# A change to a kernel

A Trainium2 kernel in raw Bass. Each change is traced through the code before it is run; then its result is given, and at the end why.

## The inputs

From the reference program:

~~~python
D_MODEL = 1024
BATCH = 1
SEQ = 256
DEPTH = 1
DEC_BATCH = 8
DEC_SEQ = 4
PAST_LEN = 256
PAGE_SIZE = 128
HEAD_DIM = 64
H_A = 8
HKV_A = 1
G_A = H_A // HKV_A
H_IDX = 8
D_IDX = 64
TOPK_A_MAX = 256
H_B = 8
HKV_B = 2
G_B = H_B // HKV_B
MOBA_BLOCK = 256
TOPK_B = 3
D_FF = 2752
ROPE_THETA = 10000.0
EPS = 1e-6
Q_BLOCK = 128
W_QA = H_A * HEAD_DIM
W_KA = HKV_A * HEAD_DIM
W_VA = HKV_A * HEAD_DIM
W_QI = H_IDX * D_IDX
W_KI = D_IDX
W_WI = H_IDX
W_QB = H_B * HEAD_DIM
W_KB = HKV_B * HEAD_DIM
W_VB = HKV_B * HEAD_DIM
N_IN = W_QA + W_KA + W_VA + W_QI + W_KI + W_WI + W_QB + W_KB + W_VB + 2 * D_MODEL
kernel_name = "hybrid_dsa_moba_macaron_step"
_drawn_inputs = setup_inputs
def setup_inputs(seed: int = 0) -> dict:
    key = jax.random.key(seed)
    ks = jax.random.split(key, 32)
    n_pages = PAST_LEN // PAGE_SIZE
    n_used = DEC_BATCH * n_pages
    n_pool = n_used + n_used // 4
    def nrm(k, shape, scale=1.0):
        return jax.random.normal(k, shape, jnp.float32) * scale
    def gain(k, shape):
        return 1.0 + 0.01 * jax.random.normal(k, shape, jnp.float32)
    page_table = jax.random.permutation(ks[7], n_pool)[:n_used].reshape(DEC_BATCH, n_pages).astype(jnp.int32)
    return {
        "x_prompt": nrm(ks[0], (BATCH, SEQ, D_MODEL)),
        "x_sample": nrm(ks[1], (DEC_BATCH, DEC_SEQ, D_MODEL)),
        "cache_k_a": nrm(ks[2], (DEPTH, n_pool, PAGE_SIZE, HKV_A, HEAD_DIM)),
        "cache_v_a": nrm(ks[3], (DEPTH, n_pool, PAGE_SIZE, HKV_A, HEAD_DIM)),
        "cache_kidx_a": nrm(ks[4], (DEPTH, n_pool, PAGE_SIZE, D_IDX)),
        "cache_k_b": nrm(ks[5], (DEPTH, n_pool, PAGE_SIZE, HKV_B, HEAD_DIM)),
        "cache_v_b": nrm(ks[6], (DEPTH, n_pool, PAGE_SIZE, HKV_B, HEAD_DIM)),
        "page_table": page_table,
        "ffn1_norm": gain(ks[8], (DEPTH, D_MODEL)),
        "ffn1_w_in": nrm(ks[9], (DEPTH, D_MODEL, 2 * D_FF), D_MODEL ** -0.5),
        "ffn1_w_out": nrm(ks[10], (DEPTH, D_FF, D_MODEL), D_FF ** -0.5),
        "mix_norm": gain(ks[11], (DEPTH, D_MODEL)),
        "w_in": nrm(ks[12], (DEPTH, D_MODEL, N_IN), D_MODEL ** -0.5),
        "q_norm_a": gain(ks[13], (DEPTH, HEAD_DIM)),
        "k_norm_a": gain(ks[14], (DEPTH, HEAD_DIM)),
        "q_norm_b": gain(ks[15], (DEPTH, HEAD_DIM)),
        "k_norm_b": gain(ks[16], (DEPTH, HEAD_DIM)),
        "gate_bias": nrm(ks[17], (DEPTH, 2 * D_MODEL), 0.01),
        "w_up_a": nrm(ks[18], (DEPTH, H_A * HEAD_DIM, D_MODEL), (H_A * HEAD_DIM) ** -0.5),
        "w_up_b": nrm(ks[19], (DEPTH, H_B * HEAD_DIM, D_MODEL), (H_B * HEAD_DIM) ** -0.5),
        "w_out": nrm(ks[20], (DEPTH, D_MODEL, D_MODEL), D_MODEL ** -0.5),
        "ffn2_norm": gain(ks[21], (DEPTH, D_MODEL)),
        "ffn2_w_in": nrm(ks[22], (DEPTH, D_MODEL, 2 * D_FF), D_MODEL ** -0.5),
        "ffn2_w_out": nrm(ks[23], (DEPTH, D_FF, D_MODEL), D_FF ** -0.5),
    }
def setup_inputs(seed=0):
    import zlib
    import numpy as np
    out = dict(_drawn_inputs(seed))
    spreads = {}
    factors = {'ffn1_norm': 7.722,
     'mix_norm': 4.898,
     'q_norm_a': 52.953,
     'k_norm_a': 32.371,
     'q_norm_b': 56.998,
     'k_norm_b': 22.032,
     'gate_bias': 64.0,
     'ffn2_norm': 42.088}
    for name, (base, spread) in spreads.items():
        noise = np.random.default_rng([zlib.crc32(name.encode()), seed]).standard_normal(out[name].shape)
        drawn = base * np.exp(spread * noise) if base else spread * noise
        out[name] = __import__('jax').numpy.asarray(drawn.astype(out[name].dtype))
    for name, factor in factors.items():
        out[name] = (out[name] * factor).astype(out[name].dtype)
    return out
~~~

## The kernel

This version passes the check below. Parts that the changes do not touch are left out, as marked.

~~~python
from contextlib import ExitStack
import numpy as np
import concourse.bass as bass
from concourse import mybir
F32 = mybir.dt.float32
F32R = mybir.dt.float32r
BF16 = mybir.dt.bfloat16
I32 = mybir.dt.int32
ALU = mybir.AluOpType
ACT = mybir.ActivationFunctionType
AX = mybir.AxisListType.X
P = 128
EPS = 1e-6
ROPE_THETA = 10000.0
NEG = -float(2.0 ** 100)
TAKEN = -3.0e38
TAKEN_LIMIT = -2.0e38
NP_TOK, N_SEQ, N_NEW = 256, 8, 4
NS_TOK = N_SEQ * N_NEW
N = NP_TOK + NS_TOK
PAST = 256
PAGE = 128
NPG = PAST // PAGE
HD = 64
HEADS = 8
TOPK_PROMPT = NP_TOK // 4
TOPK_SAMPLE = (PAST + N_NEW) // 4
NK_S = PAST + NS_TOK
D = 1024
KB = D // P
DFF = 2752
FB = -(-DFF // P)
FTAIL = DFF - (FB - 1) * P
TC = 256
NR, NU = 3, 4
AHEAD = NU
C_ID, C_SWAP, C_BLK, C_ONE = 0, P, 2 * P, 3 * P
C_COS, C_SIN = 4 * P, 4 * P + N
C_CAUSAL = C_SIN + N
C_MASKS = C_CAUSAL + 2 * P
C_EXP = C_MASKS + NK_S
C_EXPT = C_EXP + 2 * P
C_HSEL = C_EXPT + 2 * NS_TOK
C_ALL = C_HSEL + HEADS
def shape_constants():
# ... lines 46 to 48 left out
    pos = np.concatenate([np.arange(NP_TOK), np.tile(PAST + np.arange(N_NEW), N_SEQ)]).astype(np.float32)
    ang = (pos[None, :] * inv[:, None]).astype(np.float32)
    c[:, C_COS:C_COS + N] = np.tile(np.cos(ang), (4, 1))
    c[:, C_SIN:C_SIN + N] = np.tile(np.concatenate([-np.sin(ang), np.sin(ang)]), (2, 1))
# ... lines 53 to 93 left out
    def one(*cols):
        tiles.append([(0, P, 0, KB, a, w, "w_in", 0, s) for a, w, s in cols])
    ffn(1)
    first["P"] = len(tiles), len(units)
# ... lines 98 to 136 left out
U_QI, U_KA, U_KI, U_KB, U_VB, U_VW, U_QB, U_QA, U_GATE, U_END = 0, 4, 5, 6, 7, 8, 9, 13, 17, 33
NORMED = [U_KA, U_KB] + list(range(U_QB, U_QA + 4))
LAST_QUERY = {U_KB: 0, U_QB + 3: 1, U_QA + 3: 2}
ROTATED = [u for u in range(U_GATE) if u not in (U_VB, U_VW)]
GAIN_OF = {U_KA: 41, U_KB: 43} | {u: 42 for u in range(U_QB, U_QB + 4)} | {u: 40 for u in range(U_QA, U_QA + 4)}
GAIN_ROWS = 44
IDX, MOBA, DSA = 0, 1, 2
N_STEPS = 24
STEPS_OF_SLOT = {12 + i: [2 * i, 2 * i + 1] for i in range(4)} | {u: [u - 9] for u in range(17, U_END)}
KEY_SLOTS = {u: (2 * u - 2, 2 * u - 1) for u in range(1, 7)}
TOK_SLOT = 11
ROT_DELAY = 3
CHORE_SLOT, CHORES_PER_SLOT = 18, 3
def step_kind(m):
    kind, a = divmod(m, 8)
    return (kind, 1, a) if a < 4 else (kind, 0, a - 4) if a < 6 else (kind, 2, a - 6)
def step_heads(form, i):
    return (i // 2, [2 * (i % 2), 2 * (i % 2) + 1], 2 * P) if form == 1 else (i, [0, 1, 2, 3], P)
def out_group(m):
    kind, form, i = step_kind(m)
    g = (kind - 1) * 3 + {1: 0, 0: 1, 2: 2}[form]
    return g, i == {1: 3, 0: 1, 2: 1}[form]
def build(nc, a, o):
# ... lines 160 to 168 left out
    with ctx:
        sems = {}
        def sem(name):
            sems[name] = ctx.enter_context(nc.semaphore(name))
            return sems[name]
        here = [-(-nc.sbuf_base // 128) * 128]
        def sb(name, shape, dt=F32, at=None):
            size = int(np.prod(shape[1:])) * (2 if dt == BF16 else 4)
            where = here[0] if at is None else at
            t = nc.alloc_sbuf_tensor_at(name, shape, dt, offset=where)
            if at is None:
                here[0] += -(-size // 32) * 32
            return t, where
        def new(name, shape, dt=F32):
            return sb(name, shape, dt)[0]
# ... lines 184 to 192 left out
        xtok, _ = sb("xtok", [P, 3, D], at=at_h)
# ... lines 194 to 200 left out
        gates, _ = sb("gates", [P, 16, N], at=blk(20))
# ... lines 202 to 247 left out
        ps = [ctx.enter_context(nc.psum_tensor(f"ps{i}", [P, 512], F32)) for i in range(8)]
        zloc = ([qi[:, i, :] for i in range(4)] + [kv[:, i, :] for i in range(5)]
                + [qb[:, i, :] for i in range(4)] + [qa[:, i, :] for i in range(4)])
        KT_OF = {IDX: 0, MOBA: 1, DSA: 2}
        Q_OF = {IDX: qi, MOBA: qb, DSA: qa}
        K_OF = {IDX: kv[:, 1, :], MOBA: kv[:, 2, :], DSA: kv[:, 0, :]}
        c_ = lambda at, n, rows_=P: cst[0:rows_, at:at + n]
        raw_in = [sem(f"raw_in{i}") for i in range(NR)]
        (const_in, consts_in, x_in, rows_in, ptab_in, pages_in, out_done, gains_T, gains_ready, scaled_gains, masks_ready,
         xT_done, x_ready, squares_ready, ms_done, root_ready, rstd_ready, scaled, n_hi, n_lo,
         w_hi, w_lo, unit_done, gate_scaled, up_scaled, silu_done, pair_free, prod_ready, h_hi, h_lo, down_evac, keysT_done, keysT_act, keysT_dve,
         z_ready, zsq_ready, zg_ready, zms_done, zroot_ready, zrstd_ready, zn_ready, swapped, rot_ready, rot_cos, z_final, tok_T, tok_ready, wexp_ps, wexp_ready,
# ... lines 260 to 269 left out
        LOOP_TILES, LOOP_UNITS, LOOP_PAIRS = 6, 12, 6
        G_LOOPS = FB // 2 // 3
        G_HEAD = 2
        D_LOOPS = D // TC // 2
        FIRST_SPLITS = (2, 5, 7, 8)
        MS_AFTER = (2, 1)
        MS_BANK = (7, 0, 7)
        BANKS_FREE = 3
        DOWN_FREE = 3
        UP_B_BANK = (7, 6, 2, 3)
        KEYS_BANK = (3, 0)
        def landed_per_turn(n):
            return landed[n + LOOP_TILES] - landed[n]
        def keys_of(g):
            return kt[:, g // 4, :, :].rearrange("p b k -> p (b k)")[:, (g % 4) * 512:(g % 4 + 1) * 512]
        def index_among(u, those):
            return those.index(u)
        def sample_columns(ap, kind, s):
            order = "p (b s m t) -> p s m b t" if kind == MOBA else "p (b m s t) -> p s m b t"
            return ap.rearrange(order, b=N_SEQ, m=4, s=2, t=N_NEW)[:, s]
        def z_bank(u):
            return (6, 7, 1, 2)[u] if u < 4 else 6 + u % 2
        def last_of_bank(u):
            return u - 2 if u >= 6 else u - 4
        def out_views(t, bank, kind, form):
            if form < 2:
                return [(t[:, :, form * P:(form + 1) * P], bank[:, :].rearrange("p (m q) -> p m q", m=4))]
            halves = [slice(s * HD, (s + 1) * HD) for s in range(2)]
            return [(t[h, :, NP_TOK:N].rearrange("p m (b t) -> p m b t", t=N_NEW),
                     sample_columns(bank[h, 0:2 * P], kind, s)) for s, h in enumerate(halves)]
        block = ctx.enter_context(nc.Block())
        @block.sync
        def _(sp):
            def load(n, it=None, turns=1):
                if n >= NR:
                    free = max(tile_split[n - NR + LOOP_TILES * i] - LOOP_UNITS * i for i in range(turns))
                    free = free if it is None else free + LOOP_UNITS * it
                    sp.wait_ge(w_hi, free)
                    sp.wait_ge(w_lo, free)
                for p0, np_, k0, nk, c0, w, name, r0, s0 in tiles[n]:
                    src = a[name][r0:r0 + nk * np_, :]
                    if it is None:
                        src = src[:, s0:s0 + w]
                    else:
                        step = tiles[n + LOOP_TILES][0][8] - tiles[n][0][8]
                        src = src[:, bass.ds(it * step + s0, w)]
                    sp.dma_start(raw[p0:p0 + np_, n % NR, k0:k0 + nk, c0:c0 + w],
                                 src.rearrange("(k p) c -> p k c", p=np_)).then_inc(raw_in[n % NR], 16)
            sp.dma_start(xtok[:, 0:2, :], a["x_prompt"].rearrange("b (t p) d -> p (b t) d", p=P)).then_inc(x_in, 16)
            sp.dma_start(xtok[0:NS_TOK, 2, :], a["x_sample"].rearrange("b t d -> (b t) d")).then_inc(x_in, 16)
            for f in (1, 2):
                g0, d0 = first[f"G{f}"][0], first[f"D{f}"][0]
                for n in range(LOOP_TILES):
                    load(g0 + n)
                with sp.Fori(0, G_LOOPS - 1) as it:
                    for n in range(LOOP_TILES):
                        load(g0 + LOOP_TILES + n, it, G_LOOPS - 1)
                for n in range(G_LOOPS * LOOP_TILES, 2 * (FB // 2)):
                    load(g0 + n)
                with sp.Fori(0, D_LOOPS) as it:
                    for n in range(LOOP_TILES):
                        load(d0 + n, it, D_LOOPS)
                if f == 1:
                    for n in range(first["P"][0], first["G2"][0]):
                        load(n)
            yp, ys = o["y_prompt"].rearrange("b (t p) d -> p (b t) d", p=P), o["y_sample"].rearrange("b t d -> (b t) d")
            for k0, k1 in ((0, 4), (4, 6), (6, KB)):
                sp.wait_ge(y_ready, k1)
                cols = slice(k0 * P, k1 * P)
                sp.dma_start(yp[:, :, cols], ytok[:, 0:2, cols]).then_inc(out_done, 16)
                sp.dma_start(ys[:, cols], ytok[0:NS_TOK, 2, cols]).then_inc(out_done, 16)
            sp.wait_ge(out_done, 16 * 16)
        @block.gpsimd
        def _(pool):
            pool_ops = [0]
            def squares(r, ready, base):
                n = pool_ops[0]
                for k in range(KB + 1):
                    if k < KB:
# ... lines 349 to 351 left out
                        dst = sq_block[k % 2] if k else ssq
                        nc.gpsimd.tensor_tensor(dst, x[:, k, :], x[:, k, :], ALU.mult).then_inc(pool_chain, 1)
                    if k >= 2:
                        pool.wait_ge(pool_chain, n + 2 * k - 2)
# ... lines 356 to 358 left out
            squares(0, x_ready, 0)
            nc.gpsimd.dma_start(ptab[:], a["page_table"].rearrange("a b -> (a b)")[None, :]).then_inc(ptab_in, 16)
            pool.wait_ge(ptab_in, 16)
            n_pool = a["cache_k_a"].shape[1]
# ... lines 363 to 377 left out
            def sample_queries(kind):
                if kind == IDX:
                    pool.wait_ge(keysT_done, 12)
                    nc.gpsimd.memset(qz[:], 0.0).then_inc(qz_zero, 1)
                    pool.wait_ge(qz_zero, 1)
                for s in range(2):
                    half = slice(s * HD, (s + 1) * HD)
                    dst = sample_columns(qz[half, kind, :], kind, s)
                    src = Q_OF[kind][half, :, NP_TOK:N].rearrange("p m (b t) -> p m b t", t=N_NEW)
                    nc.gpsimd.tensor_copy(dst, src).then_inc(qz_ready, 1)
                    pool.wait_ge(qz_ready, 2 * kind + s + 1)
            def weigh(m):
                kind, form, i = step_kind(m)
                nh, w = {1: (2, 2 * P), 0: (4, P), 2: (1, NK_S)}[form]
                pool.wait_ge(rinv_ready, m - 7)
                pool.wait_ge(soft_done, m + 1)
                pv = probs[:, m % 2, 0:nh * w].rearrange("p (h k) -> p h k", h=nh)
                r = rinv[:, 4 * m:4 * m + nh].unsqueeze(2).to_broadcast([P, nh, w])
                nc.gpsimd.tensor_tensor(pv, pv, r, ALU.mult).then_inc(probs_ready, 1)
            for u in range(U_END):
                last_root = u - 1 == NORMED[-1]
                for m in STEPS_OF_SLOT.get(u, []):
                    if 8 <= m and not last_root:
                        weigh(m)
                if u - ROT_DELAY in ROTATED:
                    i = index_among(u - ROT_DELAY, ROTATED)
                    z = zloc[u - ROT_DELAY]
                    pool.wait_ge(swapped, i + 1)
                    nc.gpsimd.tensor_tensor(z, z, c_(C_COS, N), ALU.mult).then_inc(rot_cos, 1)
                    pool.wait_ge(rot_cos, i + 1)
                    pool.wait_ge(rot_ready, i + 1)
                    nc.gpsimd.tensor_tensor(z, z, rot_tmp[:, i % 2, :], ALU.add).then_inc(z_final, 1)
                    if u - ROT_DELAY in LAST_QUERY:
                        pool.wait_ge(z_final, i + 1)
                        sample_queries(LAST_QUERY[u - ROT_DELAY])
                if u - 1 in NORMED:
                    i = index_among(u - 1, NORMED)
                    pool.wait_ge(zg_ready, i + 1)
                    pool.wait_ge(zrstd_ready, i + 1)
                    nc.gpsimd.tensor_tensor(zloc[u - 1], zloc[u - 1], roots[:, i % 2, :], ALU.mult).then_inc(zn_ready, 1)
                if last_root:
                    for m in STEPS_OF_SLOT.get(u, []):
                        weigh(m)
                if u == TOK_SLOT:
                    pool.wait_ge(tok_ready, 3)
                    for s in range(2):
# ... lines 424 to 427 left out
        def _(act):
            act.dma_start(cst[:, 0:P], a["constants"][:, 0:P]).then_inc(const_in, 16)
            act.dma_start(rows[:], a["gain_rows"]).then_inc(rows_in, 16)
            def split_hi(v, it=0):
                n, c0, w, nk = units[v]
                step = 0 if isinstance(it, int) else landed_per_turn(n)
                act.wait_ge(raw_in[n % NR], landed[n] + step * it)
                if v >= NU:
                    act.wait_ge(unit_done, v - NU + 1 + LOOP_UNITS * it)
                nc.scalar.activation(whi[:, v % NU, 0:nk, 0:w], raw[:, n % NR, 0:nk, c0:c0 + w], ACT.Copy)\
                    .then_inc(w_hi, 1)
            preloads = [0]
            def preload(function):
                c = 5 + preloads[0]
                preloads[0] += 1
                nc.scalar.activation(eps_col[:, c:c + 1], eps_col[:, 0:1], function)
            def root(r):
                act.wait_ge(ms_done, r + 1)
                nc.scalar.activation(rms, ps[MS_BANK[r]][:, 0:N], ACT.Sqrt, bias=eps_col[:, 0:1]).then_inc(root_ready, 1)
            def norm_hi(r, k, it=0):
                act.wait_ge(scaled, KB * r + k + 1 + 4 * it)
                at = slice(k, k + 1) if isinstance(it, int) else bass.ds(4 * it + k, 1)
                nc.scalar.activation(nhi[:, at, :], tmp[:, k % 2, :, :], ACT.Copy).then_inc(n_hi, 1)
            for k in range(KB + 1):
                if k < KB:
                    act.wait_ge(xT_done, k + 1)
                    nc.scalar.activation(x[:, k, :], ps[4 + k % 4][:, 0:N], ACT.Copy).then_inc(x_ready, 1)
                if k:
                    norm_hi(0, k - 1)
                if k in FIRST_SPLITS:
                    split_hi(FIRST_SPLITS.index(k))
                if k == 3:
                    act.dma_start(cst[:, P:], a["constants"][:, P:]).then_inc(consts_in, 16)
            act.wait_ge(masks_ready, 1)
# ... lines 462 to 479 left out
            def gate_up(f):
                for p in range(G_HEAD):
                    pair(f, p)
                with act.Fori(0, G_LOOPS) as it:
                    for p in range(G_HEAD, G_HEAD + LOOP_PAIRS):
                        pair(f, p, it)
                for p in range(G_HEAD + G_LOOPS * LOOP_PAIRS, FB):
                    pair(f, p)
            def down_turn(it):
                v0 = first["D1"][1]
                for j in range(LOOP_UNITS):
                    if j % 6 >= 4:
                        norm_hi(1, 2 * (j // 6) + j % 6 - 4, it)
                    split_hi(v0 + j + AHEAD, it)
# ... lines 494 to 530 left out
            def outputs_hi(m):
                if 8 <= m - 2 < N_STEPS and out_group(m - 2)[1]:
                    g = out_group(m - 2)[0]
                    kind, form, _ = step_kind(m - 2)
                    act.wait_ge(pv_done, m - 2 - 8 + 1)
                    dst_t = bhi if kind == MOBA else ahi
                    for dst, src in out_views(dst_t, ps[5 - g % 2], kind, form):
                        ins = nc.scalar.activation(dst, src, ACT.Copy)
                    ins.then_inc(out_hi, 1)
# ... lines 540 to 588 left out
            def gate(j):
                for b in (j, 8 + j):
                    nc.scalar.activation(gates[:, b, :], gates[:, b, :], ACT.Sigmoid,
                                         bias=gains[:, 24 + b:25 + b]).then_inc(sig_ready, 1)
            gate(0)
            for j in range(8):
                if j < 7:
                    gate(j + 1)
                split_hi(vu + j + AHEAD)
                act.wait_ge(m_scaled, j + 1)
                nc.scalar.activation(mhi[:, j, :], tmp[:, j % 2, 0, :], ACT.Copy).then_inc(m_hi, 1)
            vo = first["O"][1]
# ... lines 601 to 609 left out
        def _(dve):
            chained = [0]
            def link(ins):
                chained[0] += 1
                ins.then_inc(dve_chain, 1)
                dve.wait_ge(dve_chain, chained[0])
            def split_lo(v, it=0):
                n, c0, w, nk = units[v]
                dve.wait_ge(w_hi, v + 1 + LOOP_UNITS * it)
                nc.vector.tensor_tensor(wlo[:, v % NU, 0:nk, 0:w], raw[:, n % NR, 0:nk, c0:c0 + w],
                                        whi[:, v % NU, 0:nk, 0:w].bitcast(F32), ALU.subtract).then_inc(w_lo, 1)
# ... lines 621 to 626 left out
            for c in (40, 42):
                nc.vector.tensor_scalar(gains[:, c:c + 1], gains[:, c:c + 1], HD ** -0.5, None, ALU.mult).then_inc(scaled_gains, 1)
            def scale(r, k, ready, base, it=0):
                dve.wait_ge(ready, base + k + 1 + 4 * it)
                if isinstance(it, int):
                    at, g = slice(k, k + 1), slice(8 * r + k, 8 * r + k + 1)
                    if k >= 2:
                        dve.wait_ge(n_lo, KB * r + k - 1)
                else:
                    at, g = bass.ds(4 * it + k, 1), bass.ds(4 * it + 8 * r + k, 1)
                    dve.wait_ge(n_lo, KB * r + k - 1 + 4 * it)
                nc.vector.tensor_scalar(tmp[:, k % 2, :, :], x[:, at, :], gains[:, g], None, ALU.mult).then_inc(scaled, 1)
            def norm_lo(r, k, it=0):
                dve.wait_ge(n_hi, KB * r + k + 1 + 4 * it)
                at = slice(k, k + 1) if isinstance(it, int) else bass.ds(4 * it + k, 1)
                nc.vector.tensor_tensor(nlo[:, at, :], tmp[:, k % 2, :, :], nhi[:, at, :].bitcast(F32),
                                        ALU.subtract).then_inc(n_lo, 1)
            def inverse_rms(r):
                dve.wait_ge(root_ready, r + 1)
                link(nc.vector.reciprocal(rstd[:], rms))
            for k in range(KB + 1):
                if k < KB:
                    scale(0, k, x_ready, 0)
                if k:
                    norm_lo(0, k - 1)
                if k in FIRST_SPLITS:
                    split_lo(FIRST_SPLITS.index(k))
            dve.wait_ge(consts_in, 16)
            nc.vector.tensor_copy(idb[:], c_(C_ID, P)).then_inc(masks_ready, 1)
            nc.vector.tensor_copy(causalb[:], c_(C_CAUSAL, 2 * P)).then_inc(masks_ready, 1)
            def pair(f, p, it=0):
# ... lines 658 to 660 left out
                if p == 0:
                    split_lo(v - 1 + AHEAD)
                    split_lo(v + AHEAD)
                    inverse_rms(0 if f == 1 else 2)
                dve.wait_ge(unit_done, v + 1 + LOOP_UNITS * it)
                nc.vector.tensor_tensor(act_tmp[0:w, p % 2, 0, :], ps[2 * (p % 3)][0:w, 0:N], rstd[0:w, :],
                                        ALU.mult).then_inc(gate_scaled, 1)
                if gp >= 2:
                    dve.wait_ge(h_lo, gp - 1 + LOOP_PAIRS * it)
                nc.vector.tensor_tensor(tmp[0:w, p % 2, 0, :], ps[2 * (p % 3) + 1][0:w, 0:N], rstd[0:w, :],
                                        ALU.mult).then_inc(pair_free, 1)
                if p:
                    split_lo(v - 1 + AHEAD, it)
                dve.wait_ge(silu_done, gp + 1 + LOOP_PAIRS * it)
                dve.wait_ge(pair_free, gp + 1 + BANKS_FREE + LOOP_PAIRS * it)
                nc.vector.tensor_tensor(tmp[0:w, p % 2, 0, :], act_tmp[0:w, p % 2, 0, :], tmp[0:w, p % 2, 0, :],
                                        ALU.mult).then_inc(prod_ready, 1)
                if p:
                    split_lo(v + AHEAD, it)
# ... lines 680 to 683 left out
            def gate_up(f):
                for p in range(G_HEAD):
                    pair(f, p)
                with dve.Fori(0, G_LOOPS) as it:
                    for p in range(G_HEAD, G_HEAD + LOOP_PAIRS):
                        pair(f, p, it)
                for p in range(G_HEAD + G_LOOPS * LOOP_PAIRS, FB):
                    pair(f, p)
            def down_turn(f, it, q0=0):
                v0 = first[f"D{f}"][1] + 6 * q0
                for j in range(LOOP_UNITS):
                    q, i = divmod(j, 6)
                    if i >= 4:
                        m = i - 4
                        dve.wait_ge(unit_done, v0 + j + 1 + LOOP_UNITS * it)
                        k = 2 * (q0 + q) + m
                        xk = x[:, k:k + 1, :] if isinstance(it, int) else x[:, bass.ds(4 * it + k, 1), :]
# ... lines 701 to 703 left out
                        if f == 1:
                            scale(1, k, down_evac, DOWN_FREE, it)
                            norm_lo(1, k, it)
                    if v0 + j + AHEAD < len(units):
                        split_lo(v0 + j + AHEAD, it)
                    if f == 2 and i == 2 and q0 + q:
                        for k in (2 * (q0 + q) - 2, 2 * (q0 + q) - 1):
# ... lines 711 to 717 left out
            def top_k(work, rounds, final, mask, kind_final):
                r = work.shape[0]
                def one_round(n):
                    link(nc.vector.max(best[0:r, :], work[:]))
                    if n == rounds - 1 and kind_final:
                        link(nc.vector.memset(best[0:r, kind_final:8], TAKEN))
                    link(nc.vector.match_replace(work[:], best[0:r, :], work[:], TAKEN))
                def finish():
                    link(nc.vector.tensor_scalar(work[:], work[:], TAKEN_LIMIT, NEG, ALU.is_gt, ALU.mult))
                    nc.vector.tensor_tensor(final[:], work[:], mask, ALU.add).then_inc(sel_ready, 1)
                return [lambda n=n: one_round(n) for n in range(rounds)] + [finish]
# ... lines 729 to 731 left out
            def attend(m):
                if 8 <= m < N_STEPS:
                    kind, form, i = step_kind(m)
                    nh, w = {1: (2, 2 * P), 0: (4, P), 2: (1, NK_S)}[form]
                    dve.wait_ge(logits_done, m + 1)
                    nc.vector.tensor_reduce(nmax[:, 4 * m:4 * m + nh], ps[m % 2][:, 0:nh * w].rearrange("p (h k) -> p h k", h=nh),
                                            AX, ALU.max, negate=True).then_inc(max_done, 1)
                if m == 8:
                    dve.wait_ge(score_ps, 2)
                    nc.vector.tensor_tensor(acc_s[:], ps[3][0:NS_TOK, 0:NK_S], c_(C_MASKS, NK_S, NS_TOK), ALU.add)\
                        .then_inc(score_ready, 1)
                    dve.wait_ge(score_ready, 1)
            def attend_late(m):
                if m < 6:
                    kind, form, i = step_kind(m)
                    half, blocks, w = step_heads(form, i)
                    acc = acc1 if form == 1 else acc0
                    mask = c_(C_CAUSAL, 2 * P) if form == 1 else c_(C_CAUSAL + P, P)
                    dve.wait_ge(soft_done, m + 1)
                    for j, b in enumerate(blocks):
                        h = 2 * b + half
                        ins = nc.vector.scalar_tensor_tensor(
                            acc[:], probs[:, m % 2, j * w:(j + 1) * w], wi_p[:, form, h:h + 1],
                            mask if i == 0 and j == 0 else acc[:], ALU.mult, ALU.add)
                        if j == len(blocks) - 1:
                            ins.then_inc(idx_acc, 1)
                            dve.wait_ge(idx_acc, m + 1)
                        else:
                            link(ins)
                if 8 <= m < N_STEPS:
                    nh = {1: 2, 0: 4, 2: 1}[step_kind(m)[1]]
                    dve.wait_ge(soft_done, m + 1)
                    nc.vector.reciprocal(rinv[:, 4 * m:4 * m + nh], rsum[:, 4 * m:4 * m + nh]).then_inc(rinv_ready, 1)
            def outputs_lo(m):
                if 8 <= m - 2 < N_STEPS and out_group(m - 2)[1]:
                    g = out_group(m - 2)[0]
                    kind, form, _ = step_kind(m - 2)
                    dve.wait_ge(out_hi, g + 1)
                    lo_t, hi_t = (blo, bhi) if kind == MOBA else (alo, ahi)
                    for (dst, src), (hi, _) in zip(out_views(lo_t, ps[5 - g % 2], kind, form),
                                                   out_views(hi_t, ps[5 - g % 2], kind, form)):
                        ins = nc.vector.tensor_tensor(dst, src, hi.bitcast(F32), ALU.subtract)
                    ins.then_inc(out_lo, 1)
            for u in range(U_END):
# ... lines 776 to 785 left out
                if u == 0:
                    split_lo(vp + AHEAD)
                    inverse_rms(1)
                dve.wait_ge(unit_done, vp + u + 1)
                bank = ps[z_bank(u)]
                if u < U_GATE:
                    w = units[vp + u][2]
                    nc.vector.tensor_tensor(zloc[u][0:w], bank[0:w, 0:N], rstd[0:w, :], ALU.mult).then_inc(z_ready, 1)
                else:
                    nc.vector.tensor_tensor(gates[:, u - U_GATE, :], bank[:, 0:N], rstd[:], ALU.mult).then_inc(z_ready, 1)
                if u:
                    split_lo(vp + u + AHEAD)
                for m in STEPS_OF_SLOT.get(u, []):
                    outputs_lo(m)
                if u - ROT_DELAY in ROTATED:
                    i = index_among(u - ROT_DELAY, ROTATED)
                    dve.wait_ge(swapped, i + 1)
                    if i >= 2:
                        dve.wait_ge(z_final, i - 1)
                    nc.vector.tensor_tensor(rot_tmp[:, i % 2, :], ps[4][:, 0:N], c_(C_SIN, N), ALU.mult).then_inc(rot_ready, 1)
                if u - 1 in NORMED:
                    i = index_among(u - 1, NORMED)
                    dve.wait_ge(zroot_ready, i + 1)
                    nc.vector.reciprocal(roots[:, i % 2, :], roots[:, i % 2, :]).then_inc(zrstd_ready, 1)
                for g in KEY_SLOTS.get(u, ())[1:2]:
                    dve.wait_ge(keysT_done, g + 1)
                    nc.vector.tensor_copy(keys_of(g), ps[KEYS_BANK[1]][:, :]).then_inc(keysT_dve, 1)
                if last_root:
                    for m in STEPS_OF_SLOT.get(u, []):
                        attend_late(m)
                if u == TOK_SLOT:
                    dve.wait_ge(tok_ready, 3)
                    nc.vector.tensor_scalar(wi_p[:], tok[:, 0:2, 448:456], HEADS ** -0.5, HD ** -0.5,
                                            ALU.mult, ALU.mult).then_inc(wi_ready, 1)
                    dve.wait_ge(wi_ready, 1)
                    dve.wait_ge(wexp_ps, 1)
# ... lines 822 to 825 left out
                    for g in range(2):
                        nc.vector.tensor_scalar(wexp[:, g, :], c_(C_EXPT + g * NS_TOK, NS_TOK), wcol[:, g:g + 1], None,
                                                ALU.mult).then_inc(wexp_ready, 1)
            for m in (N_STEPS, N_STEPS + 1):
                outputs_lo(m)
            assert not chores
            vu = first["U"][1]
            def merged_lo(j):
                dve.wait_ge(m_hi, j + 1)
                nc.vector.tensor_tensor(mlo[:, j, :], tmp[:, j % 2, 0, :], mhi[:, j, :].bitcast(F32), ALU.subtract).then_inc(m_lo, 1)
            for j in range(8):
                dve.wait_ge(unit_done, vu + j + 1)
                dve.wait_ge(sig_ready, 2 * j + 2)
                nc.vector.tensor_tensor(gates[:, j, :], gates[:, j, :], ps[j % 2][:, 0:N], ALU.mult)
                link(nc.vector.tensor_tensor(gates[:, 8 + j, :], gates[:, 8 + j, :], ps[UP_B_BANK[j % 4]][:, 0:N], ALU.mult))
                nc.vector.tensor_tensor(tmp[:, j % 2, 0, :], gates[:, j, :], gates[:, 8 + j, :], ALU.add).then_inc(m_scaled, 1)
                if j == 7:
                    merged_lo(j)
                split_lo(vu + j + AHEAD)
                if j < 7:
                    merged_lo(j)
            vo = first["O"][1]
            for j in range(8):
                dve.wait_ge(unit_done, vo + j + 1)
                nc.vector.tensor_tensor(x[:, j, :], ps[4 + j % 2][:, 0:N], x[:, j, :], ALU.add).then_inc(o_evac, 1)
                scale(2, j, o_evac, 0)
                if j >= 6:
                    norm_lo(2, j)
                split_lo(vo + j + AHEAD)
                if j < 6:
                    norm_lo(2, j)
            gate_up(2)
            def y_out(k):
                dve.wait_ge(yT_done, k + 1)
                bank = ps[k % 2]
                nc.vector.tensor_copy(ytok[:, 0:2, k * P:(k + 1) * P], bank[:, 0:2 * P].rearrange("p (t c) -> p t c", t=2))
                nc.vector.tensor_copy(ytok[0:NS_TOK, 2, k * P:(k + 1) * P], bank[0:NS_TOK, 2 * P:3 * P]).then_inc(y_ready, 1)
# ... lines 863 to 865 left out
                y_out(k)
        @block.tensor
        def _(pe):
            def unit(v, out, xs, it=0, kl=None, start=True, stop=True, wait_x=None, done=True):
                n, c0, w, nk = units[v]
                pe.wait_ge(w_lo, v + 1 + LOOP_UNITS * it)
                ks = range(nk) if kl is None else kl
                for i, k in enumerate(ks):
                    if wait_x:
                        wait_x(k)
                    hi, lo, r = xs(k)
                    h, l = whi[0:r, v % NU, k, 0:w], wlo[0:r, v % NU, k, 0:w]
                    nc.tensor.matmul(out[0:w, 0:N], h, hi, start=start and i == 0, stop=False)
                    nc.tensor.matmul(out[0:w, 0:N], h, lo, start=False, stop=False)
                    ins = nc.tensor.matmul(out[0:w, 0:N], l, hi, start=False, stop=stop and i == len(ks) - 1)
                if done:
                    ins.then_inc(unit_done, 1)
            ident = c_(C_ID, P)
            pe.wait_ge(const_in, 16)
            pe.wait_ge(rows_in, 16)
            nc.tensor.transpose(ps[0][:, 0:GAIN_ROWS], rows[:], cst[0:GAIN_ROWS, C_ID:C_ID + GAIN_ROWS]).then_inc(gains_T, 1)
            pe.wait_ge(x_in, 32)
            for k in range(KB):
                if k >= 4:
                    pe.wait_ge(x_ready, k - 3)
                for t in range(3):
                    r = P if t < 2 else NS_TOK
# ... lines 893 to 895 left out
            def mean_square(r):
                if r == 0:
                    pe.wait_ge(consts_in, 16)
                pe.wait_ge(squares_ready, r + 1)
                nc.tensor.matmul(ps[MS_BANK[r]][:, 0:N], c_(C_ONE, P), ssq, start=True, stop=True).then_inc(ms_done, 1)
            normed = lambda k: (nhi[:, k, :], nlo[:, k, :], P)
            def pair(f, p, it=0, r=None):
                v = first[f"G{f}"][1] + 2 * p
                pe.wait_ge(pair_free, (f - 1) * FB + p + 1 + LOOP_PAIRS * it)
                for g in range(2):
                    wait_x = (lambda k: pe.wait_ge(n_lo, KB * r + k + 1)) if r is not None and g == 0 else None
                    unit(v + g, ps[2 * (p % 3) + g], normed, it, wait_x=wait_x)
                    if p < G_HEAD and 2 * p + g == MS_AFTER[f - 1]:
                        mean_square((0, 2)[f - 1])
            def gate_up(f, r):
                for p in range(G_HEAD):
                    pair(f, p, r=r if p == 0 else None)
                with pe.Fori(0, G_LOOPS) as it:
                    for p in range(G_HEAD, G_HEAD + LOOP_PAIRS):
                        pair(f, p, it)
                for p in range(G_HEAD + G_LOOPS * LOOP_PAIRS, FB):
                    pair(f, p)
            def down_turn(f, it, q0=0, between=None):
                v = first[f"D{f}"][1] + 6 * q0
                for q in range(2):
# ... lines 921 to 930 left out
            def keys_T(g):
                if g == 0:
                    pe.wait_ge(pages_in, 16 * 7 * N_SEQ * NPG)
                if g == 1:
                    pe.wait_ge(root_ready, 2)
                if g >= 2:
                    pe.wait_ge((keysT_act, keysT_dve)[g % 2], g // 2)
                for j in range(4):
                    ins = nc.tensor.transpose(ps[KEYS_BANK[g % 2]][:, j * P:(j + 1) * P], kraw[:, g // 4, (g % 4) * 4 + j, :], ident)
                ins.then_inc(keysT_done, 1)
# ... lines 941 to 986 left out
            def sample_scores():
                pe.wait_ge(wexp_ready, 2)
                for g in range(2):
                    pe.wait_ge(soft_done, 6 + g + 1)
                    nc.tensor.matmul(ps[3][0:NS_TOK, 0:NK_S], wexp[:, g, :], probs[:, g, 0:NK_S],
                                     start=g == 0, stop=g == 1).then_inc(score_ps, 1)
# ... lines 993 to 1053 left out
            for u in range(U_END):
# ... lines 1055 to 1065 left out
                if u >= 4:
                    pe.wait_ge(z_ready, last_of_bank(u) + 1)
                wait_x = (lambda k: pe.wait_ge(n_lo, KB + k + 1)) if u == 0 else None
                unit(vp + u, ps[z_bank(u)], normed, wait_x=wait_x)
                if u == 0:
                    mean_square(1)
                if u - 1 in NORMED:
                    i = index_among(u - 1, NORMED)
                    pe.wait_ge(zsq_ready, i + 1)
                    if i:
                        pe.wait_ge(zroot_ready, i)
                    nc.tensor.matmul(ps[5][:, 0:N], c_(C_BLK, P), act_tmp[:, i % 2, 0, :], start=True, stop=True).then_inc(zms_done, 1)
                if u - ROT_DELAY in ROTATED:
                    i = index_among(u - ROT_DELAY, ROTATED)
                    if u - ROT_DELAY in NORMED:
                        pe.wait_ge(zn_ready, index_among(u - ROT_DELAY, NORMED) + 1)
                    if i:
                        pe.wait_ge(rot_ready, i)
                    nc.tensor.matmul(ps[4][:, 0:N], c_(C_SWAP, P), zloc[u - ROT_DELAY], start=True, stop=True).then_inc(swapped, 1)
                if u == TOK_SLOT:
                    pe.wait_ge(tok_ready, 3)
# ... lines 1087 to 1097 left out
            vu = first["U"][1]
            up_a = lambda j: unit(vu + j, ps[j % 2], lambda k: (ahi[:, k, :], alo[:, k, :], P), kl=range(4))
            up_b = lambda j: unit(vu + j, ps[UP_B_BANK[j % 4]], lambda k: (bhi[:, k - 4, :], blo[:, k - 4, :], P),
                                  kl=range(4, 8), done=False)
            pe.wait_ge(out_lo, 3)
            pe.wait_ge(z_ready, U_END - 1)
            up_b(0)
# ... lines 1105 to 1111 left out
            pe.wait_ge(out_lo, 6)
            for j in range(8):
                if j >= 4:
                    pe.wait_ge(m_scaled, j - 3)
                    up_b(j)
                if j >= 2:
                    pe.wait_ge(m_scaled, j - 1)
                up_a(j)
            vo = first["O"][1]
            for j in range(8):
                if j >= 2:
                    pe.wait_ge(o_evac, j - 1)
                wait_x = (lambda k: pe.wait_ge(m_lo, k + 1)) if j == 0 else None
                unit(vo + j, ps[4 + j % 2], lambda k: (mhi[:, k, :], mlo[:, k, :], P), wait_x=wait_x)
            gate_up(2, 2)
            def y_T(k):
                pe.wait_ge(down_evac, DOWN_FREE + KB + k + 1)
                if k >= 2:
                    pe.wait_ge(y_ready, k - 1)
                for t in range(3):
                    r = P if t < 2 else NS_TOK
                    ins = nc.tensor.transpose(ps[k % 2][0:r, t * P:(t + 1) * P], x[:, k, t * P:t * P + r], ident)
                ins.then_inc(yT_done, 1)
            def y_T_before(q):
                for k in (2 * q - 2, 2 * q - 1):
                    y_T(k)
# ... lines 1138 to 1141 left out
INPUTS = ("x_prompt x_sample cache_k_a cache_v_a cache_kidx_a cache_k_b cache_v_b page_table ffn1_w_in "
          "ffn1_w_out w_in w_up_a w_up_b w_out ffn2_w_in ffn2_w_out").split()
WIDE_GAINS = "ffn1_norm mix_norm ffn2_norm gate_bias".split()
HEAD_GAINS = "q_norm_a k_norm_a q_norm_b k_norm_b".split()
LAYER_WEIGHTS = "ffn1_w_in ffn1_w_out w_in w_up_a w_up_b w_out ffn2_w_in ffn2_w_out".split()
def kernel(**inputs):
# ... lines 1148 to 1151 left out
    for name in INPUTS:
        v = np.ascontiguousarray(inputs[name])
        arrays[f"in_{name}"] = v
        a[name] = nc.dram_tensor(f"in_{name}", v.shape, mybir.dt.from_np(v.dtype), kind="ExternalInput").ap()
# ... lines 1156 to 1158 left out
    rows += [np.tile(np.asarray(inputs[n]).reshape(1, HD), (1, 2)) for n in HEAD_GAINS]
    arrays["in_gain_rows"] = np.ascontiguousarray(np.concatenate(rows))
    a["gain_rows"] = nc.dram_tensor("in_gain_rows", (GAIN_ROWS, P), F32, kind="ExternalInput").ap()
    arrays["in_constants"] = shape_constants()
    a["constants"] = nc.dram_tensor("in_constants", (P, C_ALL), F32, kind="ExternalInput").ap()
# ... lines 1164 to 1168 left out
    for name, shape in returned:
        t = nc.dram_tensor(f"out_{name}", shape, F32, kind="ExternalOutput").ap()
# ... lines 1171 to 1179 left out
~~~

## The check

Each version is built for the chip and then run in the instruction-level simulator with its race detector on. The run must end, and the outputs must be finite and agree with the reference within bounds. A version can fail by a data race, a semaphore race, a deadlock, NaN or inf, wrong values, a read of memory that it has not written, or a refusal by the build. The simulator fills memory that was never written with NaN and refuses most reads of bytes that still belong to an earlier tile. The race detector takes semaphore waits and drains, with what follows from them, as order. Queue order serves between TensorE's matmuls and transposes, except in the row-tile case below; on another engine it does not order a compute instruction's write after an earlier compute instruction's read, whatever the distance. It also counts as data races, when nothing orders them, two engines on one PSUM bank and 32-partition quadrant, reads included; two matmuls from different row tiles of one tiling mode into one bank and quadrant; and two Pool instructions in which different Q7 cores both read or both write the same 16 partitions, the cores being counted from each operand's start partition. A wait on an engine's compute instruction covers its earlier compute instructions. Most reads of SBUF or PSUM bytes last written under another tensor's name are refused, padding included.

## Change 1, to the kernel above

~~~diff
--- before.py
+++ after.py
@@ -253,6 +253,7 @@
         K_OF = {IDX: kv[:, 1, :], MOBA: kv[:, 2, :], DSA: kv[:, 0, :]}
         c_ = lambda at, n, rows_=P: cst[0:rows_, at:at + n]
         raw_in = [sem(f"raw_in{i}") for i in range(NR)]
+        up_b_done, gated, x_rest_in = sem("up_b_done"), sem("gated"), sem("x_rest_in")
         (const_in, consts_in, x_in, rows_in, ptab_in, pages_in, out_done, gains_T, gains_ready, scaled_gains, masks_ready,
          xT_done, x_ready, squares_ready, ms_done, root_ready, rstd_ready, scaled, n_hi, n_lo,
          w_hi, w_lo, unit_done, gate_scaled, up_scaled, silu_done, pair_free, prod_ready, h_hi, h_lo, down_evac, keysT_done, keysT_act, keysT_dve,
@@ -271,7 +272,7 @@
         G_LOOPS = FB // 2 // 3
         G_HEAD = 2
         D_LOOPS = D // TC // 2
-        FIRST_SPLITS = (2, 5, 7, 8)
+        FIRST_SPLITS = {1: (0,), 5: (1,), 8: (2, 3)}
         MS_AFTER = (2, 1)
         MS_BANK = (7, 0, 7)
         BANKS_FREE = 3
@@ -315,8 +316,10 @@
                         src = src[:, bass.ds(it * step + s0, w)]
                     sp.dma_start(raw[p0:p0 + np_, n % NR, k0:k0 + nk, c0:c0 + w],
                                  src.rearrange("(k p) c -> p k c", p=np_)).then_inc(raw_in[n % NR], 16)
-            sp.dma_start(xtok[:, 0:2, :], a["x_prompt"].rearrange("b (t p) d -> p (b t) d", p=P)).then_inc(x_in, 16)
             sp.dma_start(xtok[0:NS_TOK, 2, :], a["x_sample"].rearrange("b t d -> (b t) d")).then_inc(x_in, 16)
+            for cols, x_part_in in ((slice(0, D // 2), x_in), (slice(D // 2, D), x_rest_in)):
+                sp.dma_start(xtok[:, 0:2, cols], a["x_prompt"].rearrange("b (t p) d -> p (b t) d", p=P)[:, :, cols])\
+                    .then_inc(x_part_in, 16)
             for f in (1, 2):
                 g0, d0 = first[f"G{f}"][0], first[f"D{f}"][0]
                 for n in range(LOOP_TILES):
@@ -395,10 +398,10 @@
                 r = rinv[:, 4 * m:4 * m + nh].unsqueeze(2).to_broadcast([P, nh, w])
                 nc.gpsimd.tensor_tensor(pv, pv, r, ALU.mult).then_inc(probs_ready, 1)
             for u in range(U_END):
-                last_root = u - 1 == NORMED[-1]
-                for m in STEPS_OF_SLOT.get(u, []):
-                    if 8 <= m and not last_root:
-                        weigh(m)
+                if u - 1 != NORMED[-1]:
+                    for m in STEPS_OF_SLOT.get(u, []):
+                        if 8 <= m:
+                            weigh(m)
                 if u - ROT_DELAY in ROTATED:
                     i = index_among(u - ROT_DELAY, ROTATED)
                     z = zloc[u - ROT_DELAY]
@@ -410,14 +413,14 @@
                     if u - ROT_DELAY in LAST_QUERY:
                         pool.wait_ge(z_final, i + 1)
                         sample_queries(LAST_QUERY[u - ROT_DELAY])
+                if u - 1 == NORMED[-1]:
+                    for m in STEPS_OF_SLOT.get(u, []):
+                        weigh(m)
                 if u - 1 in NORMED:
                     i = index_among(u - 1, NORMED)
                     pool.wait_ge(zg_ready, i + 1)
                     pool.wait_ge(zrstd_ready, i + 1)
                     nc.gpsimd.tensor_tensor(zloc[u - 1], zloc[u - 1], roots[:, i % 2, :], ALU.mult).then_inc(zn_ready, 1)
-                if last_root:
-                    for m in STEPS_OF_SLOT.get(u, []):
-                        weigh(m)
                 if u == TOK_SLOT:
                     pool.wait_ge(tok_ready, 3)
                     for s in range(2):
@@ -454,8 +457,8 @@
                     nc.scalar.activation(x[:, k, :], ps[4 + k % 4][:, 0:N], ACT.Copy).then_inc(x_ready, 1)
                 if k:
                     norm_hi(0, k - 1)
-                if k in FIRST_SPLITS:
-                    split_hi(FIRST_SPLITS.index(k))
+                for v in FIRST_SPLITS.get(k, ()):
+                    split_hi(v)
                 if k == 3:
                     act.dma_start(cst[:, P:], a["constants"][:, P:]).then_inc(consts_in, 16)
             act.wait_ge(masks_ready, 1)
@@ -649,8 +652,8 @@
                     scale(0, k, x_ready, 0)
                 if k:
                     norm_lo(0, k - 1)
-                if k in FIRST_SPLITS:
-                    split_lo(FIRST_SPLITS.index(k))
+                for v in FIRST_SPLITS.get(k, ()):
+                    split_lo(v)
             dve.wait_ge(consts_in, 16)
             nc.vector.tensor_copy(idb[:], c_(C_ID, P)).then_inc(masks_ready, 1)
             nc.vector.tensor_copy(causalb[:], c_(C_CAUSAL, 2 * P)).then_inc(masks_ready, 1)
@@ -704,6 +707,10 @@
                         if f == 1:
                             scale(1, k, down_evac, DOWN_FREE, it)
                             norm_lo(1, k, it)
+                    if f == 1 and i == 4:
+                        continue
+                    if f == 1 and i == 5:
+                        split_lo(v0 + j - 1 + AHEAD, it)
                     if v0 + j + AHEAD < len(units):
                         split_lo(v0 + j + AHEAD, it)
                     if f == 2 and i == 2 and q0 + q:
@@ -803,6 +810,9 @@
                     if i >= 2:
                         dve.wait_ge(z_final, i - 1)
                     nc.vector.tensor_tensor(rot_tmp[:, i % 2, :], ps[4][:, 0:N], c_(C_SIN, N), ALU.mult).then_inc(rot_ready, 1)
+                if last_root:
+                    for m in STEPS_OF_SLOT.get(u, []):
+                        attend_late(m)
                 if u - 1 in NORMED:
                     i = index_among(u - 1, NORMED)
                     dve.wait_ge(zroot_ready, i + 1)
@@ -810,9 +820,6 @@
                 for g in KEY_SLOTS.get(u, ())[1:2]:
                     dve.wait_ge(keysT_done, g + 1)
                     nc.vector.tensor_copy(keys_of(g), ps[KEYS_BANK[1]][:, :]).then_inc(keysT_dve, 1)
-                if last_root:
-                    for m in STEPS_OF_SLOT.get(u, []):
-                        attend_late(m)
                 if u == TOK_SLOT:
                     dve.wait_ge(tok_ready, 3)
                     nc.vector.tensor_scalar(wi_p[:], tok[:, 0:2, 448:456], HEADS ** -0.5, HD ** -0.5,
@@ -833,27 +840,34 @@
             def merged_lo(j):
                 dve.wait_ge(m_hi, j + 1)
                 nc.vector.tensor_tensor(mlo[:, j, :], tmp[:, j % 2, 0, :], mhi[:, j, :].bitcast(F32), ALU.subtract).then_inc(m_lo, 1)
+            def gate_b(j):
+                dve.wait_ge(sig_ready, 2 * j + 2)
+                dve.wait_ge(up_b_done, j + 1)
+                nc.vector.tensor_tensor(gates[:, 8 + j, :], gates[:, 8 + j, :], ps[UP_B_BANK[j % 4]][:, 0:N],
+                                        ALU.mult).then_inc(gated, 1)
+            gate_b(0)
             for j in range(8):
                 dve.wait_ge(unit_done, vu + j + 1)
-                dve.wait_ge(sig_ready, 2 * j + 2)
-                nc.vector.tensor_tensor(gates[:, j, :], gates[:, j, :], ps[j % 2][:, 0:N], ALU.mult)
-                link(nc.vector.tensor_tensor(gates[:, 8 + j, :], gates[:, 8 + j, :], ps[UP_B_BANK[j % 4]][:, 0:N], ALU.mult))
+                nc.vector.tensor_tensor(gates[:, j, :], gates[:, j, :], ps[j % 2][:, 0:N], ALU.mult).then_inc(gated, 1)
+                dve.wait_ge(gated, 2 * j + 2)
                 nc.vector.tensor_tensor(tmp[:, j % 2, 0, :], gates[:, j, :], gates[:, 8 + j, :], ALU.add).then_inc(m_scaled, 1)
-                if j == 7:
-                    merged_lo(j)
+                if j < 7:
+                    gate_b(j + 1)
+                if j < 6:
+                    split_lo(vu + j + AHEAD)
+                merged_lo(j)
+            for j in (6, 7):
                 split_lo(vu + j + AHEAD)
-                if j < 7:
-                    merged_lo(j)
             vo = first["O"][1]
             for j in range(8):
                 dve.wait_ge(unit_done, vo + j + 1)
                 nc.vector.tensor_tensor(x[:, j, :], ps[4 + j % 2][:, 0:N], x[:, j, :], ALU.add).then_inc(o_evac, 1)
                 scale(2, j, o_evac, 0)
-                if j >= 6:
-                    norm_lo(2, j)
+                if j < 6:
+                    split_lo(vo + j + AHEAD)
+                norm_lo(2, j)
+            for j in (6, 7):
                 split_lo(vo + j + AHEAD)
-                if j < 6:
-                    norm_lo(2, j)
             gate_up(2)
             def y_out(k):
                 dve.wait_ge(yT_done, k + 1)
@@ -866,7 +880,7 @@
                 y_out(k)
         @block.tensor
         def _(pe):
-            def unit(v, out, xs, it=0, kl=None, start=True, stop=True, wait_x=None, done=True):
+            def unit(v, out, xs, it=0, kl=None, start=True, stop=True, wait_x=None, done=None):
                 n, c0, w, nk = units[v]
                 pe.wait_ge(w_lo, v + 1 + LOOP_UNITS * it)
                 ks = range(nk) if kl is None else kl
@@ -878,14 +892,16 @@
                     nc.tensor.matmul(out[0:w, 0:N], h, hi, start=start and i == 0, stop=False)
                     nc.tensor.matmul(out[0:w, 0:N], h, lo, start=False, stop=False)
                     ins = nc.tensor.matmul(out[0:w, 0:N], l, hi, start=False, stop=stop and i == len(ks) - 1)
-                if done:
-                    ins.then_inc(unit_done, 1)
+                ins.then_inc(unit_done if done is None else done, 1)
             ident = c_(C_ID, P)
             pe.wait_ge(const_in, 16)
             pe.wait_ge(rows_in, 16)
             nc.tensor.transpose(ps[0][:, 0:GAIN_ROWS], rows[:], cst[0:GAIN_ROWS, C_ID:C_ID + GAIN_ROWS]).then_inc(gains_T, 1)
-            pe.wait_ge(x_in, 32)
             for k in range(KB):
+                if k == 0:
+                    pe.wait_ge(x_in, 32)
+                if k == KB // 2:
+                    pe.wait_ge(x_rest_in, 16)
                 if k >= 4:
                     pe.wait_ge(x_ready, k - 3)
                 for t in range(3):
@@ -1098,7 +1114,7 @@
             vu = first["U"][1]
             up_a = lambda j: unit(vu + j, ps[j % 2], lambda k: (ahi[:, k, :], alo[:, k, :], P), kl=range(4))
             up_b = lambda j: unit(vu + j, ps[UP_B_BANK[j % 4]], lambda k: (bhi[:, k - 4, :], blo[:, k - 4, :], P),
-                                  kl=range(4, 8), done=False)
+                                  kl=range(4, 8), done=up_b_done)
             pe.wait_ge(out_lo, 3)
             pe.wait_ge(z_ready, U_END - 1)
             up_b(0)
@@ -1112,7 +1128,7 @@
             pe.wait_ge(out_lo, 6)
             for j in range(8):
                 if j >= 4:
-                    pe.wait_ge(m_scaled, j - 3)
+                    pe.wait_ge(gated, 2 * j - 6)
                     up_b(j)
                 if j >= 2:
                     pe.wait_ge(m_scaled, j - 1)
~~~

### Trace

1. The diff, in order.
   - New semaphores `up_b_done`, `gated`, `x_rest_in`.
   - `FIRST_SPLITS` becomes a dict, so units 0, 1, 2 and 3 are split at k = 1, 5, 8 and 8.
   - The `xtok` load: sample tokens first, then the prompt in two column halves.
   - Pool, u = 17: `weigh(8)` moves ahead of the `roots` multiply.
   - ACT and DVE use the new split dict.
   - DVE `down_turn`, f = 1: the `split_lo` of i = 4 moves to i = 5.
   - DVE, u = 17: `attend_late(8)` moves ahead of the `roots` reciprocal.
   - DVE up phase: `gate_b(j)` is split off, `link` goes, and the splits of j = 6, 7 come after the loop.
   - DVE O phase: the splits of j = 6, 7 come after the loop.
   - PE: `done` is now a semaphore, the `xtok` waits are divided, `up_b` increments `up_b_done`, and `up_b(4..7)` waits on `gated`.

2. Input load. `x_in` receives 16 from the sample DMA and 16 from prompt columns 0..511. PE waits `x_in` 32 before k = 0. That is the full total, so no partial count of two DMAs can satisfy it. Columns 512..1023 increment `x_rest_in`, waited at 16 when k = 4. Block k is 128 columns, so k = 0..3 lie in the first half. The transpose line itself is left out, but `x` block k holds feature columns k*P. The sample DMA carries all 1024 columns into partitions 0..31 of `xtok[.,2]` and is inside the 32. Both halves are issued before any weight load on SP, so nothing blocks them.

3. First splits. Do both engines agree on w_hi order? ACT at k = 1: x evacuation, `norm_hi(0,0)`, `split_hi(0)`. DVE at k = 1: `scale(0,1)`, `norm_lo(0,0)`, `split_lo(0)` waiting w_hi 1. At k = 8 both finish `norm_*(0,7)` and then take 2 and 3. `split_hi(0)` waits only for a raw tile, and the first three loads have no wait (`if n >= NR`). Later loads wait for w_hi and w_lo, which reach 4 without PE since v < NU. PE's unit 0 needs w_lo 1 and n_lo 1..8; units 1 to 3 then find their splits. No cycle forms.

4. u = 17. NORMED ends at 16 and STEPS_OF_SLOT[17] = [8]. DVE `attend_late(8)` waits soft_done 9, writes `rinv`, increments rinv_ready; only then comes the reciprocal of `roots[:, 1]`. Pool `weigh(8)` waits rinv_ready 1 and soft_done 9, both available before zrstd_ready 10. Could ACT need the reciprocal before softmax 8? The ACT slot lines are left out. In the printed lines zrstd_ready is consumed only by Pool's multiply, and zn_ready 10 by PE at u = 19 for unit 16. The two operations share no bytes (`rinv` and `probs` against `roots` and `zloc[16]`). DVE's `last_root` was already read later in the same iteration, from an assignment in left-out lines; Pool's uses are all replaced. No printed wait closes a loop.

5. `down_turn`, f = 1. At j = 4 DVE waits unit_done v0+5, evacuates, scales, runs `norm_lo`, and continues. At j = 5 it waits unit_done v0+6. PE's unit v0+5 needs w_lo v0+6, produced at j = 1, so it is available. ACT at j = 4 does `split_hi(v0+8)`, needing unit_done v0+5 and its raw tile. With two units per tile, that tile's slot came from units v0+2, v0+3, already split. ACT at j = 5 does `norm_hi`, fed by DVE's j = 5 scale, which precedes the delayed splits. DVE then does `split_lo(v0+8)` and `split_lo(v0+9)`, in order. ACT's `split_hi(v0+9)` needs unit_done v0+6, already awaited. At j = 10, 11 the same holds for v0+14, v0+15. PE's v0+6, v0+7 use the splits of j = 2, 3. Each turn still counts 12 increments.

6. Up phase counts. The order of increments on `gated` is b0 = 1, a0 = 2, b1 = 3, a1 = 4; in general b(j) = 2j+1 and a(j) = 2j+2. The add waits `gated` 2j+2: 2 at j = 0, 8 at j = 3, 16 at j = 7. Both products have completed there, which replaces `link`. Only DVE increments it. Sigmoid order: `gate_b(j)` waits sig_ready 2j+2, covering both columns j and 8+j, and precedes the a-product on the same engine.

7. PSUM reuse. `up_b(4)` writes bank 7, last read by b0 (count 1); PE waits 2. `up_b(7)` writes bank 3, read by b3 (count 7); PE waits 8. The wait 2j-6 names a(j-4), just after the reader, and a wait covers earlier instructions. `gate_b(j+1)` reads only after up_b_done j+2, with PE's `up_b` increments in order. `up_a(j)` still waits m_scaled j-1, after the read of ps[j%2]. Banks 2, 3, 6, 7 and 0, 1 are disjoint.

8. Does the earlier `gate_b(j+1)` deadlock? At DVE j = 3, b4 needs up_b_done 5. PE runs `up_a(3)` on m_scaled 2, then `up_b(4)` on gated 2 and w_lo vu+5, split at DVE j = 0. At j = 6, b7 needs `up_b(7)`: `up_a(6)` needs m_scaled 5 (DVE j = 4), gated 8 is present, and w_lo vu+8 came at j = 3. ACT's `split_hi(vu+4+j)` needs unit_done vu+j+1, already required by DVE's a-product. All proceed.

9. `tmp` write after read. Queue order does not serve on DVE. The add of j writes `tmp[j%2]`, read by `merged_lo(j-2)`. At j-1 the wait on `gated` 2j names a(j-1), issued after `merged_lo(j-2)`, so it covers that read. ACT's read is covered by m_hi. At the O boundary `scale(2,0)` rewrites tmp[0] after `merged_lo(6)`, covered by gated 16. `scale(2,1)` rewrites tmp[1] after `merged_lo(7)`; `scale(2,0)` has waited o_evac 1, a DVE instruction after that read. Closed.

10. Delayed splits. vu+10 and vu+11 follow `merged_lo(7)`. PE's O units 0, 1 use vu+8, vu+9, split at j = 4, 5, and need m_lo 8, given before the delayed splits. ACT's hi splits of vu+10, vu+11 need raw slots whose earlier units vu+4, vu+5 are split. In O, vo+10 and vo+11 follow `norm_lo(2,7)`. PE's vo+7 uses j = 3's split, and vo+8, vo+9 use j = 4, 5. Raw slots there depend on vo+2 to vo+5, split after `merged_lo(7)` and at j = 0, 1. ACT's O lines are left out; in the printed waits nothing before `norm_lo(2,7)` requires those lo splits.

11. `unit` with `done=None`: every printed caller but `up_b` takes the default. `up_b(1..3)` sit in left-out lines but go through the changed lambda. unit_done for vu+j still comes from `up_a(j)`, which on PE follows `up_b(j)`, so the `whi`/`wlo` slots stay protected. The ops added are the same kinds on legal memories.

12. Weighing: no fault appears. The riskiest new access is `gate_b(j+1)` reading a rotating bank ahead of time, paired with PE's rewrite; `pe.wait_ge(gated, 2 * j - 6)` and `dve.wait_ge(up_b_done, j + 1)` close it. The remaining doubt is ACT's unprinted order at u = 17 and in O. The forecast is a pass.

Verdict before the run: it passes the check (chance of passing: 88 in 100).

### Result

The version passed the check.

## Why change 1 passed

A near version failed with a semaphore race:

~~~text
SemaphoreRace: PE (I-3442) waits for semaphore $107 x_in >= 32, which can be met by SP (I-109) (incremented it to 16), SP (I-110) (incremented it to 32) and also by SP (I-110) (incremented it to 32), SP (I-111) (incremented it to 48): on hardware the wait may pass after either.
~~~

From that version to this one:

~~~diff
--- before.py
+++ after.py
@@ -254,5 +254,5 @@
         c_ = lambda at, n, rows_=P: cst[0:rows_, at:at + n]
         raw_in = [sem(f"raw_in{i}") for i in range(NR)]
-        up_b_done, gated = sem("up_b_done"), sem("gated")
+        up_b_done, gated, x_rest_in = sem("up_b_done"), sem("gated"), sem("x_rest_in")
         (const_in, consts_in, x_in, rows_in, ptab_in, pages_in, out_done, gains_T, gains_ready, scaled_gains, masks_ready,
          xT_done, x_ready, squares_ready, ms_done, root_ready, rstd_ready, scaled, n_hi, n_lo,
@@ -318,6 +318,7 @@
                                  src.rearrange("(k p) c -> p k c", p=np_)).then_inc(raw_in[n % NR], 16)
             sp.dma_start(xtok[0:NS_TOK, 2, :], a["x_sample"].rearrange("b t d -> (b t) d")).then_inc(x_in, 16)
-            for cols in (slice(0, D // 2), slice(D // 2, D)):
-                sp.dma_start(xtok[:, 0:2, cols], a["x_prompt"].rearrange("b (t p) d -> p (b t) d", p=P)[:, :, cols]).then_inc(x_in, 16)
+            for cols, x_part_in in ((slice(0, D // 2), x_in), (slice(D // 2, D), x_rest_in)):
+                sp.dma_start(xtok[:, 0:2, cols], a["x_prompt"].rearrange("b (t p) d -> p (b t) d", p=P)[:, :, cols])\
+                    .then_inc(x_part_in, 16)
             for f in (1, 2):
                 g0, d0 = first[f"G{f}"][0], first[f"D{f}"][0]
@@ -898,6 +899,8 @@
             nc.tensor.transpose(ps[0][:, 0:GAIN_ROWS], rows[:], cst[0:GAIN_ROWS, C_ID:C_ID + GAIN_ROWS]).then_inc(gains_T, 1)
             for k in range(KB):
-                if k % 4 == 0:
-                    pe.wait_ge(x_in, 16 * (2 + k // 4))
+                if k == 0:
+                    pe.wait_ge(x_in, 32)
+                if k == KB // 2:
+                    pe.wait_ge(x_rest_in, 16)
                 if k >= 4:
                     pe.wait_ge(x_ready, k - 3)
~~~

The easiest place to break was the divided `xtok` load. Here `x_in` receives 16 from the sample DMA and 16 from prompt columns 0..511, so `pe.wait_ge(x_in, 32)` asks for everything that semaphore ever gets. Columns 512..1023 increment `x_rest_in`, and `pe.wait_ge(x_rest_in, 16)` stands at k = 4, where `KB // 2` puts the second half.

The near version sent all three DMAs to `x_in` and waited `16 * (2 + k // 4)`, which is 32 at k = 0 with a total of 48. The message shows the 32 reachable by I-109 with I-110, or by I-110 with I-111. These are likely the sample load, first half and second half, in issue order. In the second case the 32 does not identify which loads are in.

The message shows the wait reachable by different increments; the deciding rule is that an increment the wait does not count, but that can fill its count in place of one it does, must be ordered after the wait or after the increments it counts, and nothing orders these three loads so. The Trainium skill's DMA page gives the chip's reason: a DMA's engines finish independently, so two DMAs in flight on one semaphore can fill a count before the earlier has landed. Transposes could then read unlanded `xtok` bytes; not run on a chip.

Another new handshake, `gated`, is incremented by DVE alone in queue order. `pe.wait_ge(gated, 2 * j - 6)` names the A product just after the B-bank read.

The trace in hindsight. Step 2 decided it: 32 is the full total on `x_in`, and the second half has its own semaphore. Steps 6 to 9 recount correctly: b(j) is 2j+1, a(j) is 2j+2, and `up_b(4)` and `up_b(7)` wait for 2 and 8.

Step 3 is false in "which reach 4 without PE". ACT issues splits 0, 1 and 2, 3 only after `xT_done` waits of 2, 6 and 8, which PE's transposes meet. Those transposes need at most split 0 in ACT's queue, which waits only for a raw tile loaded without a wait, so no cycle follows.

Steps 4 and 10 left open ACT's order at u = 17 and in the O phase, in left-out lines; the pass settles both for the simulator. Step 10's raw-slot pairing also rests on the unprinted weight plan.

To carry over. When a load is divided into more DMAs, add up every increment on its semaphore: a wait below the total while the others are in flight does not say which part landed, so check that each separately awaited part has its own semaphore, or that the later increments are ordered after the wait or after the increments it counts.
